# A change to a kernel

A Trainium2 kernel in Tile for eight cores. Each change is traced through the code before it is run; then its result is given, and at the end why.

## The inputs

From the reference program:

~~~python
D_MODEL = 1024
BATCH = 1
SEQ = 1024
DEPTH = 1
DEC_BATCH = 1
DEC_SEQ = 4096
PAST_LEN = 128
HEAD_DIM = 64
N_HEADS = 8
KV_HEADS = 2
GROUP = N_HEADS // KV_HEADS
D_ATTN = N_HEADS * HEAD_DIM
D_KV = KV_HEADS * HEAD_DIM
D_CONV = D_MODEL // 2
CONV_GROUPS = 8
D_MIX = D_ATTN + D_CONV
WINDOW = 128
BLOCK = 128
KEY_SPAN = BLOCK + 2 * WINDOW
CONV_K = 31
CONV_PAD = (CONV_K - 1) // 2
PROJ_WIDTH = D_ATTN + 2 * D_KV + D_ATTN + 2 * D_CONV + D_CONV
SPLITS = (D_ATTN, D_ATTN + D_KV, D_ATTN + 2 * D_KV, 2 * D_ATTN + 2 * D_KV,
          2 * D_ATTN + 2 * D_KV + 2 * D_CONV)
EPS = 1e-6
NEG = -1e30
kernel_name = "hymba_swa_conformer_encoder"
_drawn_inputs = setup_float32
def setup_float32(seed: int = 0) -> dict:
    key = jax.random.key(0)
    ks = jax.random.split(key, 12)
    f32 = jnp.float32
    x_prompt = jax.random.normal(ks[0], (BATCH, SEQ, D_MODEL), f32)
    x_sample = jax.random.normal(ks[1], (DEC_BATCH, DEC_SEQ, D_MODEL), f32)
    norm_g = 1.0 + 0.02 * jax.random.normal(ks[2], (DEPTH, D_MODEL), f32)
    w_in = jax.random.normal(ks[3], (DEPTH, D_MODEL, PROJ_WIDTH), f32) * D_MODEL ** -0.5
    attn_sink = 0.5 * jax.random.normal(ks[4], (DEPTH, N_HEADS), f32)
    dw_w = jax.random.normal(ks[5], (DEPTH, CONV_K, D_CONV), f32) * CONV_K ** -0.5
    dw_b = 0.02 * jax.random.normal(ks[6], (DEPTH, D_CONV), f32)
    conv_ln_g = 1.0 + 0.02 * jax.random.normal(ks[7], (DEPTH, D_CONV), f32)
    conv_ln_b = 0.02 * jax.random.normal(ks[8], (DEPTH, D_CONV), f32)
    w_out = jax.random.normal(ks[9], (DEPTH, D_MIX, D_MODEL), f32) * D_MIX ** -0.5
    final_g = 1.0 + 0.02 * jax.random.normal(ks[10], (D_MODEL,), f32)
    return {"x_prompt": x_prompt, "x_sample": x_sample, "norm_g": norm_g, "w_in": w_in,
            "attn_sink": attn_sink, "dw_w": dw_w, "dw_b": dw_b, "conv_ln_g": conv_ln_g,
            "conv_ln_b": conv_ln_b, "w_out": w_out, "final_g": final_g}
def setup_float32(seed=0):
    import zlib
    import numpy as np
    out = dict(_drawn_inputs(seed))
    spreads = {}
    factors = {'norm_g': 6.787,
     'attn_sink': 8.0,
     'dw_b': 18.662,
     'conv_ln_g': 34.932,
     'conv_ln_b': 35.617,
     'final_g': 8.497}
    for name, (base, spread) in spreads.items():
        noise = np.random.default_rng([zlib.crc32(name.encode()), seed]).standard_normal(out[name].shape)
        drawn = base * np.exp(spread * noise) if base else spread * noise
        out[name] = __import__('jax').numpy.asarray(drawn.astype(out[name].dtype))
    for name, factor in factors.items():
        out[name] = (out[name] * factor).astype(out[name].dtype)
    return out
def setup_inputs():
    return {k: jnp.asarray(v).astype(jnp.bfloat16) for k, v in setup_float32(0).items()}
~~~

## The kernel

This version passes the check below.

~~~python
import numpy as np
from concourse import bass, mybir
from concourse.libnrt import PhysicalAddress
from concourse.replica_groups import get_dma_mask_from_physical, logical_to_physical_core_id
BF = mybir.dt.bfloat16
F32 = mybir.dt.float32
ACT = mybir.ActivationFunctionType
ALU = mybir.AluOpType
D = 1024
NB = 5
T = NB * 128
EPS = 1e-6
SEG = (0, 544)
PADT = 704
GROUPS = [list(range(8))]
def input_shard_spec():
    ax = ("core_a", "core_b", "hbm")
    return {"x_prompt": (None, ax, None), "x_sample": (None, ax, None)}
def _tables():
    q = np.arange(128)[:, None]
    j = np.arange(384)[None, :]
    dist = np.abs(q - j + 128)
    far = np.where(dist <= 128, dist, 1e33).astype(np.float32)
    stack = (np.arange(128)[:, None] % 32 == np.arange(32)[None, :]).astype(np.float32)
    ident = np.eye(128, dtype=np.float32)
    edge = np.zeros((8, 2), np.float32)
    edge[0, 0] = 1e33
    edge[7, 1] = 1e33
    return ident, far, stack, edge
def kernel(tc, ins, outs):
    nc = tc.nc
    V, G, A, PE, SP = nc.vector, nc.gpsimd, nc.scalar, nc.tensor, nc.sync
    ident_np, far_np, stack_np, edge_np = _tables()
    ident_d = nc.inline_tensor(ident_np, "k_ident")
    far_d = nc.inline_tensor(far_np, "k_far")
    stack_d = nc.inline_tensor(stack_np, "k_stack")
    edge_d = nc.inline_tensor(edge_np, "k_edge")
    w_in = ins["w_in"][0]
    w_out_d = ins["w_out"][0]
    pid = nc.partition_id()
    from contextlib import ExitStack
    from itertools import chain, repeat
    with ExitStack() as top:
        a = top.enter_context(tc.sbuf_pool(name="a", bufs=1))
        ov = top.enter_context(tc.sbuf_pool(name="ov", bufs=1))
        wk = top.enter_context(tc.sbuf_pool(name="wk", bufs=2))
        psum = top.enter_context(tc.psum_pool(name="ps", bufs=2))
        top.enter_context(tc.manual_schedule(engines={nc.gpsimd.engine}))
        x = a.tile([128, NB, D], BF, name="x")
        mixT = a.tile([128, 8, T], BF, name="mixT")
        w_out = a.tile([128, 8, D], BF, name="w_out")
        fg = a.tile([128, D], BF, name="fg")
        ident = a.tile([128, 128], BF, name="ident")
        mhalf = a.tile([128, 8], F32, name="mhalf")
        gate = a.tile([128, 8, T], BF, name="gate")
        qT = a.tile([128, 4, T], BF, name="qT")
        kv = a.tile([128, 2, 9, 128], BF, name="kv")
        def over(shape, dt, name, offset):
            return ov.tile(shape, dt, name=name, offset=offset)
        h2 = over([128, 4, PADT], BF, "h2", 97792)
        hT = over([128, 8, T], BF, "hT", 75264)
        identf = over([128, 128], F32, "identf", 74752)
        kvr = over([128, 10, 768], BF, "kvr", 54272)
        her = over([128, 10, 256], BF, "her", 16384)
        V.memset(mixT[:, 0, 0:512], 0.0)
        dw = over([32, 512], BF, "dw", 72704)
        V.memset(dw[:], 0.0)
        A.dma_start(out=identf[:], in_=ident_d[:, :])
        ng = a.tile([128, 8], BF, name="ng")
        G.dma_start(out=ng[:], in_=ins["norm_g"][0].rearrange("(k p) -> p k", p=128))
        for tb in range(4):
            SP.dma_start(out=x[:, tb, :], in_=ins["x_sample"][0, tb * 128:(tb + 1) * 128, :])
        SP.dma_start(out=x[:, 4, :], in_=ins["x_prompt"][0])
        w = {}
        offs = {"kv": (512, 256, 16384), "u": (1280, 1024, 0), "ga": (768, 512, 37888), "q": (0, 512, 21504),
                "gc": (2304, 512, 46080)}
        for name, (c0, n, off) in offs.items():
            w[name] = over([128, 8, n], BF, "w_" + name, off)
        pieces = [("u", 512, 512, 2), ("u", 0, 512, 2), ("ga", 0, 512, 4),
                  ("gc", 0, 512, 8)]
        SP.dma_start(out=w["kv"][:], in_=w_in[:, 512:768].rearrange("(k p) n -> p k n", p=128))
        for k in (0, 4):
            SP.dma_start(out=w["q"][:, k:k + 4, :], in_=w_in[k * 128:(k + 4) * 128, 0:512].rearrange("(k p) n -> p k n", p=128))
        far = over([128, 384], F32, "far", 69632)
        SP.dma_start(out=far[:], in_=far_d[:, :])
        SP.dma_start(out=dw[0:31, :], in_=ins["dw_w"][0])
        prm = a.tile([128, 3, 4], BF, name="prm")
        for i, nm in enumerate(("dw_b", "conv_ln_g", "conv_ln_b")):
            SP.dma_start(out=prm[:, i, :], in_=ins[nm][0].rearrange("(b p) -> p b", p=128))
        sinkb = a.tile([128, 8], BF, name="sinkb")
        SP.dma_start(out=sinkb[:], in_=ins["attn_sink"][0:1, :].broadcast_to([128, 8]))
        stackf = a.tile([128, 32], F32, name="stackf")
        SP.dma_start(out=stackf[:], in_=stack_d[:, :])
        for name, h, m, kk in pieces:
            c0 = offs[name][0]
            for k in range(0, 8, kk):
                SP.dma_start(out=w[name][:, k:k + kk, h:h + m],
                             in_=w_in[k * 128:(k + kk) * 128, c0 + h:c0 + h + m].rearrange("(k p) n -> p k n", p=128))
        SP.dma_start(out=w_out[:], in_=w_out_d.rearrange("(k p) n -> p k n", p=128))
        V.memset(mhalf[:], -0.5)
        for s in (0, 9):
            V.memset(kvr[:, s, :], 0.0)
        V.memset(h2[:, :, 542:544], 0.0)
        V.memset(h2[:, :, 702:704], 0.0)
        he = a.tile([128, 4, 4, 16], BF, name="he")
        V.memset(he[:], 0.0)
        onesm = a.tile([128, 128], BF, name="onesm")
        V.memset(onesm[:], 1.0 / 512)
        ones1 = a.tile([128, 128], BF, name="ones1")
        V.memset(ones1[:], 1.0)
        V.tensor_copy(ident[:], identf[:])
        ident4 = a.tile([128, 128], BF, name="ident4")
        V.tensor_scalar(ident4[:], identf[:], 4.0, None, ALU.mult)
        ngf = a.tile([128, 8], F32, name="ngf")
        V.tensor_copy(ngf[:], ng[:])
        ss = a.tile([128, NB], F32, name="ss")
        rr = a.tile([128, NB], F32, name="rr")
        kp = psum.tile([128, 512], F32, name="kp", tag="s", bufs=3)
        vp = psum.tile([128, 512], F32, name="vp", tag="s", bufs=3)
        kvp = psum.tile([128, 2, 128], F32, name="kvp", tag="s", bufs=3)
        xn, tp = {}, {}
        def square(tb):
            junk = wk.tile([128, D], BF, name="junk", tag="t1")
            A.activation(junk[:], x[:, tb, :], ACT.Square, scale=1.0 / 32, accum_out=ss[:, tb:tb + 1])
            G.tensor_scalar(ss[:, tb:tb + 1], ss[:, tb:tb + 1], EPS, 0.0, ALU.add, ALU.add)
            G.tensor_tensor(rr[:, tb:tb + 1], ss[:, tb:tb + 1], mhalf[:, 0:1], ALU.pow)
        def normed(tb):
            xn[tb] = wk.tile([128, D], BF, name="xn", tag="t2")
            V.tensor_scalar(xn[tb][:], x[:, tb, :], rr[:, tb:tb + 1], None, ALU.mult)
            tp[tb] = psum.tile([128, 8, 128], BF, name="tp", tag="t")
            for k in range(8):
                PE.transpose(tp[tb][:, k, :], xn[tb][:, k * 128:(k + 1) * 128], ident[:])
        def moved(tb):
            tok = slice(tb * 128, (tb + 1) * 128)
            n = 8 if tb < 2 else 5
            V.tensor_tensor(hT[:, 0:n, tok], tp[tb][:, 0:n, :], ngf[:, 0:n].unsqueeze(2).broadcast_to([128, n, 128]),
                            ALU.mult)
            for k in range(n, 8):
                A.mul(hT[:, k, tok], tp[tb][:, k, :], ngf[:, k:k + 1])
        def keys(tb):
            tok = slice(tb * 128, (tb + 1) * 128)
            ko = kp[:, tok] if tb < 4 else kvp[:, 0, :]
            vo = vp[:, tok] if tb < 4 else kvp[:, 1, :]
            for k in range(8):
                PE.matmul(ko, w["kv"][:, k, 0:128], hT[:, k, tok], start=k == 0, stop=k == 7)
            for k in range(8):
                PE.matmul(vo, hT[:, k, tok], w["kv"][:, k, 128:256], start=k == 0, stop=k == 7)
        dve_order = ExitStack()
        dve_order.enter_context(tc.manual_schedule(engines={nc.vector.engine}))
        with tc.manual_schedule(engines={nc.tensor.engine}):
            for tb in range(NB):
                square(tb)
            warm = psum.tile([128, 512], F32, name="warm", tag="p", bufs=1)
            for _ in range(9):
                PE.matmul(warm[:], mixT[:, 0, 0:128], mixT[:, 0, 0:512], start=True, stop=True)
            normed(0)
            PE.matmul(warm[:], mixT[:, 0, 0:128], mixT[:, 0, 0:512], start=True, stop=True)
            normed(1)
            for _ in range(2):
                PE.matmul(warm[:], mixT[:, 0, 0:128], mixT[:, 0, 0:512], start=True, stop=True)
            for tb in range(NB):
                moved(tb)
                if tb + 2 < NB:
                    normed(tb + 2)
                keys(tb)
        wq2 = over([128, 8, 4, 2, 64], BF, "wq2", 29696)
        for g in range(2):
            V.tensor_copy(wq2[:, :, :, g, :], w["q"][:, :, g * 256:(g + 1) * 256].rearrange("p k (i n) -> p k i n", i=4))
        A.copy(kv[:, 0, 1:5, :].rearrange("p b t -> p (b t)"), kp[:])
        A.copy(kv[:, 1, 1:5, :].rearrange("p b t -> p (b t)"), vp[:])
        A.copy(kv[:, :, 7, :], kvp[:])
        kve = a.tile([128, 2, 3, 128], BF, name="kve")
        for e, s in enumerate((7, 4, 1)):
            V.tensor_copy(kve[:, :, e, :], kv[:, :, s, :])
        edge = a.tile([128, 2], F32, name="edge")
        G.dma_start(out=edge[:], in_=edge_d[bass.ds(pid, 1), :].broadcast_to([128, 2]))
        G.dma_start(out=fg[:], in_=ins["final_g"][None, :].broadcast_to([128, D]))
        bias = [over([128, 8, 384], BF, "bias0", 85504), over([128, 8, 384], BF, "bias1", 91648),
                over([128, 8, 384], BF, "bias2", 103424), over([128, 8, 384], BF, "bias3", 109568)]
        def build_bias(v):
            fv = far
            if v:
                fv = over([128, 384], F32, "farv%d" % v, 71168)
                G.tensor_copy(fv[:], far[:])
                if v & 1:
                    G.tensor_scalar(fv[:, 0:128], far[:, 0:128], edge[:, 0:1], 0.0, ALU.add, ALU.add)
                if v & 2:
                    G.tensor_scalar(fv[:, 256:384], far[:, 256:384], edge[:, 1:2], 0.0, ALU.add, ALU.add)
            for h in range(8):
                G.tensor_scalar(bias[v][:, h, :], fv[:], -(2.0 ** -(h + 1)), 0.0, ALU.mult, ALU.add)
        build_bias(0)
        with tc.collective(replica_groups=GROUPS, shared_outs=[kvr[:]], sems=1) as cc:
            inc = cc.remote_dma_broadcast_einops(kvr[:, 1:9, :], kve[:].rearrange("p a b c -> p (a b c)"),
                                                 remote_sem=cc.sems[0], repeat="R p f -> S p R f")
            cc.wait_inc(cc.sems[0], inc, acquire=[kvr[:]])
        prmf = a.tile([128, 3, 4], F32, name="prmf")
        hprm = a.tile([128, 3, 4], F32, name="hprm")
        sink = a.tile([128, 8], F32, name="sink")
        nsink = a.tile([128, 8], F32, name="nsink")
        stack = a.tile([128, 32], BF, name="stack")
        wst = a.tile([128, 16, 8], BF, name="wst")
        wc = a.tile([128, 128, 32], BF, name="wc")
        def params():
            V.tensor_copy(prmf[:], prm[:])
            V.tensor_scalar(hprm[:], prm[:], 0.5, None, ALU.mult)
            V.tensor_copy(sink[:], sinkb[:])
            V.tensor_scalar(nsink[:], sinkb[:], -1.0, None, ALU.mult)
            V.tensor_copy(stack[:], stackf[:])
            dwT = over([32, 16, 32], BF, "dwT", 73728)
            V.transpose(dwT[:].rearrange("p a b -> p (a b)"), dw[:])
            for j in range(4):
                V.tensor_scalar(wst[32 * j:32 * j + 32, :, :], dwT[:, :, j::4], 0.5, None, ALU.mult)
        def build_wc():
            G.tensor_tensor(wc[:], stack[:].unsqueeze(1).broadcast_to([128, 128, 32]),
                            wst[:].rearrange("p a k -> p (a k)").unsqueeze(2).broadcast_to([128, 128, 32]), ALU.mult)
        def banks(tags):
            while True:
                yield from tags
        def proj(wt, c0, big, small, late=False):
            for k in range(8):
                lhsT = wt[:, k, c0:c0 + 128]
                PE.matmul(big, lhsT, hT[:, k, 0:512], start=k == 0, stop=k == 7)
                if not late:
                    PE.matmul(small, lhsT, hT[:, k, 512:640], start=k == 0, stop=k == 7)
                yield
            if late:
                for k in range(8):
                    PE.matmul(small, wt[:, k, c0:c0 + 128], hT[:, k, 512:640], start=k == 0, stop=k == 7)
                yield
        BUFS = {"m": 2, "p": 1, "s": 3, "t": 2}
        def bank(tag):
            return psum.tile([128, 512], F32, name="bk_" + tag, tag=tag, bufs=BUFS[tag])
        def gates(nm, tags):
            o = 0 if nm == "ga" else 4
            for i in range(4):
                pb = bank(next(tags))
                for k in range(8):
                    PE.matmul(pb[:], w[nm][:, k, i * 128:(i + 1) * 128], hT[:, k, 0:512], start=k == 0, stop=k == 7)
                    yield
                tg = wk.tile([128, 512], BF, name="tg")
                A.activation(tg[:], pb[:], ACT.Tanh, scale=0.5)
                V.scalar_tensor_tensor(gate[:, o + i, 0:512], tg[:], 1.0, pb[:], ALU.add, ALU.mult)
            pp = bank("p")
            for i in range(4):
                for k in range(8):
                    PE.matmul(pp[:, i * 128:(i + 1) * 128], w[nm][:, k, i * 128:(i + 1) * 128], hT[:, k, 512:640],
                              start=k == 0, stop=k == 7)
                    if k % 4 == 3:
                        yield
            tg = wk.tile([128, 512], BF, name="tg")
            A.activation(tg[:], pp[:], ACT.Tanh, scale=0.5)
            V.scalar_tensor_tensor(gate[:, o:o + 4, 512:640], tg[:].rearrange("p (i t) -> p i t", i=4), 1.0,
                                   pp[:].rearrange("p (i t) -> p i t", i=4), ALU.add, ALU.mult)
        def drain(gen):
            for _ in gen:
                pass
        params()
        dve_order.close()
        def queries():
            qp = bank("p")
            for i in range(4):
                qb = bank("m")
                yield from proj(wq2[:].rearrange("p k i g n -> p k (i g n)"), i * 128, qb[:], qp[:, i * 128:(i + 1) * 128])
                A.mul(qT[:, i, 0:512], qb[:], 0.125)
            A.mul(qT[:, :, 512:640], qp[:].rearrange("p (i t) -> p i t", i=4), 0.125)
        done, ungated = set(), []
        bias_of = (bias[1], bias[0], bias[0], bias[2], bias[3])
        def attention(tb, fill):
            bt = bias_of[tb]
            fill = iter(fill) if isinstance(fill, tuple) else repeat(fill)
            s0 = tb if tb < 4 else 6
            tok = slice(tb * 128, (tb + 1) * 128)
            nm_ = wk.tile([128, 8], F32, name="nm_")
            sm = wk.tile([128, 8], F32, name="sm")
            av = wk.tile([128, 8, 64], F32, name="av", bufs=1)
            def scores(i):
                ps = []
                for g in range(2):
                    sp_ = psum.tile([128, 384], F32, name="sp_", tag="s", bufs=3)
                    PE.matmul(sp_[:], qT[64 * g:64 * g + 64, i, tok],
                              kv[64 * g:64 * g + 64, 0, s0:s0 + 3, :].rearrange("p a t -> p (a t)"),
                              start=True, stop=True)
                    ps.append(sp_)
                out = []
                for g in range(2):
                    h = 4 * g + i
                    V.tensor_tensor_reduce(ps[g][:], ps[g][:], bt[:, h, :], -1.0, nsink[:, h:h + 1],
                                           ALU.add, ALU.min, nm_[:, h:h + 1])
                    p = wk.tile([128, 384], BF, name="p", bufs=4)
                    A.activation(p[:], ps[g][:], ACT.Exp, bias=nm_[:, h:h + 1], scale=-1.0, accum_out=sm[:, h:h + 1])
                    out.append(p)
                return out
            nxt = scores(0)
            yield next(fill)
            for i in range(4):
                cur = nxt
                if i < 3:
                    nxt = scores(i + 1)
                yield next(fill)
                ptv = psum.tile([128, 512], F32, name="ptv", tag="t", bufs=2)
                pt = ptv[:].bitcast(BF)
                for g in range(2):
                    for kb in range(3):
                        c = (g * 3 + kb) * 128
                        PE.transpose(pt[:, c:c + 128], cur[g][:, kb * 128:(kb + 1) * 128], ident[:])
                pts = wk.tile([128, 2, 3, 128], BF, name="pts")
                (V.tensor_copy if i % 2 else A.copy)(pts[:].rearrange("p g k t -> p (g k t)"), pt[:, 0:768])
                yield next(fill)
                if i == 3:
                    es = wk.tile([128, 8], F32, name="es")
                    V.tensor_tensor(es[:], nm_[:], sink[:], ALU.add)
                    A.activation(es[:], es[:], ACT.Exp)
                    den = wk.tile([128, 8], F32, name="den")
                    V.tensor_tensor(den[:], es[:], sm[:], ALU.add)
                    V.tensor_scalar(den[:], den[:], 0.5, None, ALU.mult)
                    rd = wk.tile([128, 8], F32, name="rd")
                    V.reciprocal(rd[:], den[:])
                for g in range(2):
                    for kb in range(3):
                        PE.matmul(ptv[:, 384 + 64 * g:448 + 64 * g], pts[:, g, kb, :],
                                  kv[:, 1, s0 + kb, 64 * g:64 * g + 64], start=kb == 0, stop=kb == 2)
                A.copy(av[:, i::4, :], ptv[:, 384:512].rearrange("p (g d) -> p g d", g=2))
            ao = wk.tile([128, 8, 64], BF, name="ao")
            V.tensor_tensor(ao[:], av[:], rd[:].unsqueeze(2).broadcast_to([128, 8, 64]), ALU.mult)
            yield 2 * next(fill)
            aoT = psum.tile([128, 4, 128], BF, name="aoT", tag="t", bufs=2)
            for i in range(4):
                PE.transpose(aoT[:, i, :], ao[:].rearrange("p h d -> p (h d)")[:, i * 128:(i + 1) * 128], ident[:])
            if "ga" in done:
                V.tensor_tensor(mixT[:, 0:4, tok], aoT[:], gate[:, 0:4, tok], ALU.mult)
            else:
                V.tensor_copy(mixT[:, 0:4, tok], aoT[:])
                ungated.append(tok)
        hc = over([128, 4, T], BF, "hc", 97792)
        def conv_mm(pb, b, k, c):
            for q in range(4):
                PE.matmul(pb(slice(32 * q, 32 * q + 32)), wc[:, (4 * b + q) * 8 + k, :], st[:, b, q, c[0] + 4 * k:c[1] + 4 * k],
                          start=k == 0, stop=k == 7, tile_position=(0, 32 * q))
        def conv_a():
            for b in range(4):
                pb = bank("m")
                for k in range(8):
                    conv_mm(lambda r: pb[r, 0:384], b, k, (0, 384))
                    yield
                A.activation(hc[:, b, 0:384], pb[:, 0:384], ACT.Identity, bias=prmf[:, 0, b:b + 1])
        def conv_b():
            for b in range(4):
                pb = bank("m")
                for o, c in ((0, 384), (128, 544)):
                    for k in range(8):
                        conv_mm(lambda r: pb[r, o:o + 128], b, k, (c, c + 128))
                        if k % 2:
                            yield
                A.activation(hc[:, b, 384:640], pb[:, 0:256], ACT.Identity, bias=prmf[:, 0, b:b + 1])
        rbs = a.tile([128, T], BF, name="rbs")
        def conv_norm(c0, c1, waits):
            n = c1 - c0
            for _ in range(waits[0]):
                yield
            pn = bank("p")
            for b in range(4):
                PE.matmul(pn[:, 0:n], onesm[:], hc[:, b, c0:c1], start=b == 0, stop=b == 3)
            sq = over([128, 4, n], BF, "sq%d" % c0, 94208 if c0 else 37888)
            for b in range(4):
                V.tensor_tensor(hc[:, b, c0:c1], hc[:, b, c0:c1], pn[:, 0:n], ALU.subtract)
                (A.activation(sq[:, b, :], hc[:, b, c0:c1], ACT.Square) if b % 2 == 0 else
                 G.tensor_tensor(sq[:, b, :], hc[:, b, c0:c1], hc[:, b, c0:c1], ALU.mult))
            for _ in range(waits[1]):
                yield
            nb = n // 128
            for t in range(nb):
                for b in range(4):
                    PE.matmul(pn[:, n + t:n + t + 1], sq[:, b, t * 128:(t + 1) * 128], onesm[:, 0:1],
                              start=b == 0, stop=b == 3)
            ve = wk.tile([128, 8], F32, name="ve")
            V.tensor_scalar(ve[:, 0:nb], pn[:, n:n + nb], EPS, None, ALU.add)
            rs = wk.tile([128, 8], F32, name="rs")
            G.tensor_tensor(rs[:, 0:nb], ve[:, 0:nb], mhalf[:, 0:nb], ALU.pow)
            dg = wk.tile([128, 3, 128], BF, name="dg")
            for t in range(nb):
                V.tensor_scalar(dg[:, t, :], ident[:], rs[:, t:t + 1], None, ALU.mult)
            for _ in range(waits[2]):
                yield
            PE.matmul(pn[:, 0:n], ones1[:], dg[:, 0:nb, :].rearrange("p a t -> p (a t)"), start=True, stop=True)
            A.copy(rbs[:, c0:c1], pn[:, 0:n])
        def conv_out(t0, n):
            z0 = wk.tile([128, 4, n], BF, name="z0", tag="t1")
            tz = wk.tile([128, 4, n], BF, name="tz", tag="t2")
            V.tensor_tensor(z0[:], hc[:, :, t0:t0 + n], rbs[:, t0:t0 + n].unsqueeze(1).broadcast_to([128, 4, n]), ALU.mult)
            for b in range(4):
                A.activation(tz[:, b, :], z0[:, b, :], ACT.Tanh, scale=hprm[:, 1, b:b + 1], bias=hprm[:, 2, b:b + 1])
                V.tensor_scalar(z0[:, b, :], z0[:, b, :], prmf[:, 1, b:b + 1], prmf[:, 2, b:b + 1], ALU.mult, ALU.add)
            for b in (0, 2):
                (G if b else V).tensor_tensor(z0[:, b:b + 2, :], z0[:, b:b + 2, :], gate[:, 4 + b:6 + b, t0:t0 + n], ALU.mult)
                V.scalar_tensor_tensor(mixT[:, 4 + b:6 + b, t0:t0 + n], tz[:, b:b + 2, :], 1.0, z0[:, b:b + 2, :],
                                       ALU.add, ALU.mult)
        ev = {tb: (22528 + 14336 * n, "e%d" % tb) for n, tb in enumerate((1, 2, 0, 3, 4))}
        cnt = [0]
        P2P = (1, 2, 0, 4, 3)
        NEAR, FAR = (0, 64, 128), (0, 32, 64, 128)
        def along(g, h):
            for _ in g:
                next(h, None)
                yield 1
            drain(h)
        last = ExitStack()
        slots = {}
        def open_last():
            for tb in P2P:
                slots[tb] = over([128, 7, D], BF, ev[tb][1], ev[tb][0])
            slots["cc"] = last.enter_context(tc.collective(replica_groups=GROUPS,
                                                           shared_outs=[slots[tb][:] for tb in P2P], sems=5 * (len(NEAR) + len(FAR) - 2)))
        def send(tb, o):
            every, cc = slots[tb], slots["cc"]
            for arm in tc.SwitchCoreId([mybir.EngineType.Pool], n=128):
                rank = arm.logical % 8
                root = arm.logical - rank
                dst = [logical_to_physical_core_id(root + r, arm.node_id_4) for r in range(8)]
                to = PhysicalAddress.from_phys(dst[0], node_id=arm.node_id_4)
                masks = [get_dma_mask_from_physical(d, dst[0]) for d in dst]
                if rank == 0:
                    cc.wait_entry_barrier(synchronizes=[every[:]])
                for sem, rows, ranks in parts(tb):
                    if rank in ranks:
                        cc.remote_dma(every[rows, rank - 1, :], o[rows, :], remote_sem=cc.sems[sem], pid=to.pnc,
                                      routing_id=to.rid, dma_engine_mask=masks[rank])
                    if rank == 0:
                        cc.wait_inc(cc.sems[sem], sum(masks[r].bit_count() for r in ranks),
                                    acquire=[every[rows, ranks[0] - 1:ranks[-1], :]])
            return every
        def parts(tb):
            at = P2P.index(tb)
            cuts = [(r, a, b) for r, c in ((range(1, 4), NEAR), (range(4, 8), FAR)) for a, b in zip(c, c[1:])]
            return [(len(cuts) * at + n, slice(a, b), r) for n, (r, a, b) in enumerate(cuts)]
        def output(tb, tg=("m", "m"), step=1):
            n_ = cnt[0]
            cnt[0] += 1
            o = over([128, D], BF, "o%d" % tb, 109568 + 2048 * n_ if n_ < 3 else 103424 + 2048 * (n_ - 3))
            s2 = wk.tile([128, 4], F32, name="s2")
            ps = [bank(t) for t in tg]
            for n in range(2):
                PE.matmul(ps[n][:], ident4[:], x[:, tb, n * 512:(n + 1) * 512], start=True, stop=False)
                yield
            for k0 in (0, 4):
                for n in range(2):
                    for k in range(k0, k0 + 4):
                        PE.matmul(ps[n][:], mixT[:, k, tb * 128:(tb + 1) * 128], w_out[:, k, n * 512:(n + 1) * 512],
                                  start=False, stop=k == 7)
                        if k % step == step - 1:
                            yield
            for n in range(2):
                junk = wk.tile([128, 512], BF, name="junk2")
                A.activation(junk[:], ps[n][:], ACT.Square, scale=1.0 / 32, accum_out=s2[:, n:n + 1])
            G.tensor_scalar(s2[:, 2:3], s2[:, 0:1], s2[:, 1:2], 16 * EPS, ALU.add, ALU.add)
            G.tensor_tensor(s2[:, 3:4], s2[:, 2:3], mhalf[:, 0:1], ALU.pow)
            V.scalar_tensor_tensor(o[:, 0:512], ps[0][:], s2[:, 3:4], fg[:, 0:512], ALU.mult, ALU.mult)
            A.activation(o[:, 512:1024], ps[1][:], ACT.Copy, scale=s2[:, 3:4])
            V.tensor_tensor(o[:, 512:1024], o[:, 512:1024], fg[:, 512:1024], ALU.mult)
            if tb < 4:
                dst = outs[1][0].rearrange("(r b p) f -> b p r f", r=8, b=4)[tb]
            else:
                dst = outs[0][0].rearrange("(r p) f -> p r f", r=8)
            G.dma_start(out=dst[:, 0, :], in_=o[:], cond=pid == 0)
            every = send(tb, o)
            for _, rows, ranks in parts(tb):
                SP.dma_start(out=dst[rows, ranks[0]:ranks[-1] + 1, :], in_=every[rows, ranks[0] - 1:ranks[-1], :],
                             cond=pid == 0)
        def mix(main, filler):
            for n in main:
                for _ in range(n):
                    next(filler, None)
        def seq(*gens):
            for g in gens:
                for _ in g:
                    yield 1
        for s in (0, 9):
            V.memset(her[:, s, :], 0.0)
        def conv_in():
            for b in range(4):
                if b % 2 == 0:
                    pp = bank("p")
                    pv = pp[:].rearrange("p (b e t) -> p b e t", b=2, e=2)
                gb, vb = bank("m"), bank("m")
                yield from proj(w["u"], 512 + b * 128, gb[:], pv[:, b % 2, 0, :], b % 2 == 0)
                tg = wk.tile([128, 512], BF, name="tg")
                A.activation(tg[:], gb[:], ACT.Tanh, scale=0.5)
                yield from proj(w["u"], b * 128, vb[:], pv[:, b % 2, 1, :])
                V.scalar_tensor_tensor(h2[:, b, 15:527], tg[:], 1.0, vb[:], ALU.add, ALU.mult)
                if b % 2:
                    tg = wk.tile([128, 512], BF, name="tg")
                    tp_ = tg[:, 0:256].rearrange("p (b t) -> p b t", b=2)
                    A.activation(tp_, pv[:, :, 0, :], ACT.Tanh, scale=0.5)
                    V.scalar_tensor_tensor(h2[:, b - 1:b + 1, 559:687], tp_, 1.0, pv[:, :, 1, :], ALU.add, ALU.mult)
            for e, o in enumerate((559, 15, 687 - 15, 527 - 15)):
                V.tensor_copy(he[:, :, e, 0:15], h2[:, :, o:o + 15])
        top.enter_context(tc.manual_schedule(engines={nc.tensor.engine}))
        coll = ExitStack()
        cc = coll.enter_context(tc.collective(replica_groups=GROUPS, shared_outs=[her[:]], sems=1))
        build_bias(1)
        kvr6 = kvr[:].rearrange("p s (a e t) -> p s a e t", a=2, e=3)
        G.tensor_copy(kv[:, :, 0, :], kvr6[:, bass.ds(pid, 1), :, 1, :].squeeze(1))
        G.tensor_copy(kv[:, :, 6, :], kvr6[:, bass.ds(pid, 1), :, 0, :].squeeze(1))
        G.tensor_copy(kv[:, :, 5, :], kvr6[:, bass.ds(pid + 2, 1), :, 2, :].squeeze(1))
        G.tensor_copy(kv[:, :, 8, :], kvr6[:, bass.ds(pid + 2, 1), :, 0, :].squeeze(1))
        build_bias(3)
        build_bias(2)
        build_wc()
        st = over([128, 4, 4, PADT], BF, "st", 0)
        def exchange():
            inc = cc.remote_dma_broadcast_einops(her[:, 1:9, :], he[:].rearrange("p a b c -> p (a b c)"),
                                                 remote_sem=cc.sems[0], repeat="R p f -> S p R f")
            cc.wait_inc(cc.sems[0], inc, acquire=[her[:]])
            coll.close()
            her6 = her[:].rearrange("p s (b e t) -> p s b e t", b=4, e=4)
            G.tensor_copy(h2[:, :, 544:559], her6[:, bass.ds(pid, 1), :, 2, 0:15].squeeze(1))
            G.tensor_copy(h2[:, :, 0:15], her6[:, bass.ds(pid, 1), :, 3, 0:15].squeeze(1))
            G.tensor_copy(h2[:, :, 687:702], her6[:, bass.ds(pid + 2, 1), :, 0, 0:15].squeeze(1))
            G.tensor_copy(h2[:, :, 527:542], her6[:, bass.ds(pid + 2, 1), :, 1, 0:15].squeeze(1))
            for q in range(4):
                for j in range(4):
                    (SP if j % 2 else G).dma_start(out=st[32 * j:32 * j + 32, :, q, 0:PADT - 3],
                                                   in_=h2[32 * q:32 * q + 32, :, j:j + PADT - 3])
        def stream():
            yield from queries()
            yield from conv_in()
            exchange()
            yield from gates("ga", banks(("m",)))
            done.add("ga")
            for tok in ungated:
                G.tensor_tensor(mixT[:, 0:4, tok], mixT[:, 0:4, tok], gate[:, 0:4, tok], ALU.mult)
            yield from conv_a()
            yield from along(conv_b(), conv_norm(0, 384, (5, 14, 10)))
            yield from along(gates("gc", banks(("m",))), conv_norm(384, 640, (3, 11, 8)))
            conv_out(128, 256)
            open_last()
            yield from output(1, step=4)
            conv_out(0, 128)
            yield from output(2, ("p", "s"))
            conv_out(384, 256)
            yield from output(0)
            yield from output(4, ("s", "s"))
        f = stream()
        for _ in range(9):
            next(f)
        mix(chain(attention(1, (9, 6, 5, 5, 5, 4, 4, 3, 3, 3)), *(attention(tb, n) for tb, n in ((2, 5), (0, 5), (4, 7), (3, 5)))), f)
        drain(f)
        drain(output(3, ("t", "t")))
        last.close()
~~~

## The check

Each version is built for the chip and then run in the instruction-level simulator with its race detector on. The run must end, and the outputs must be finite and agree with the reference within bounds. A version can fail by a data race, a semaphore race, a deadlock, NaN or inf, wrong values, a read of memory that it has not written, or a refusal by the build. The simulator fills memory that was never written with NaN and refuses most reads of bytes that still belong to an earlier tile. Tile gives a tile its slot at its first write; tiles of one tag take their slots in the order in which the code first writes them, while other ready work may be reordered; a deadlock over slots is found when the kernel is built.

## Change 1, to the kernel above

~~~diff
--- before.py
+++ after.py
@@ -231,6 +231,9 @@
         def bank(tag):
             return psum.tile([128, 512], F32, name="bk_" + tag, tag=tag, bufs=BUFS[tag])
         def gates(nm, tags):
+            yield from gates_sample(nm, tags)
+            yield from gates_prompt(nm, "p", hT[:, :, 512:640])
+        def gates_sample(nm, tags):
             o = 0 if nm == "ga" else 4
             for i in range(4):
                 pb = bank(next(tags))
@@ -240,10 +243,12 @@
                 tg = wk.tile([128, 512], BF, name="tg")
                 A.activation(tg[:], pb[:], ACT.Tanh, scale=0.5)
                 V.scalar_tensor_tensor(gate[:, o + i, 0:512], tg[:], 1.0, pb[:], ALU.add, ALU.mult)
-            pp = bank("p")
+        def gates_prompt(nm, tag, hp):
+            o = 0 if nm == "ga" else 4
+            pp = bank(tag)
             for i in range(4):
                 for k in range(8):
-                    PE.matmul(pp[:, i * 128:(i + 1) * 128], w[nm][:, k, i * 128:(i + 1) * 128], hT[:, k, 512:640],
+                    PE.matmul(pp[:, i * 128:(i + 1) * 128], w[nm][:, k, i * 128:(i + 1) * 128], hp[:, k, :],
                               start=k == 0, stop=k == 7)
                     if k % 4 == 3:
                         yield
@@ -394,7 +399,7 @@
                 (G if b else V).tensor_tensor(z0[:, b:b + 2, :], z0[:, b:b + 2, :], gate[:, 4 + b:6 + b, t0:t0 + n], ALU.mult)
                 V.scalar_tensor_tensor(mixT[:, 4 + b:6 + b, t0:t0 + n], tz[:, b:b + 2, :], 1.0, z0[:, b:b + 2, :],
                                        ALU.add, ALU.mult)
-        ev = {tb: (22528 + 14336 * n, "e%d" % tb) for n, tb in enumerate((1, 2, 0, 3, 4))}
+        ev = {tb: (off, "e%d" % tb) for off, tb in ((0, 1), (14336, 2), (28672, 0), (54272, 3), (68608, 4))}
         cnt = [0]
         P2P = (1, 2, 0, 4, 3)
         NEAR, FAR = (0, 64, 128), (0, 32, 64, 128)
@@ -431,7 +436,8 @@
         def parts(tb):
             at = P2P.index(tb)
             cuts = [(r, a, b) for r, c in ((range(1, 4), NEAR), (range(4, 8), FAR)) for a, b in zip(c, c[1:])]
-            return [(len(cuts) * at + n, slice(a, b), r) for n, (r, a, b) in enumerate(cuts)]
+            order = (0, 2, 1, 3, 4) if at < 2 else range(5)
+            return [(len(cuts) * at + n, slice(a, b), r) for n, (r, a, b) in ((n, cuts[n]) for n in order)]
         def output(tb, tg=("m", "m"), step=1):
             n_ = cnt[0]
             cnt[0] += 1
@@ -526,16 +532,19 @@
             exchange()
             yield from gates("ga", banks(("m",)))
             done.add("ga")
+            hTp = over([128, 8, 128], BF, "hTp", 43008)
+            G.tensor_copy(hTp[:], hT[:, :, 512:640])
             for tok in ungated:
                 G.tensor_tensor(mixT[:, 0:4, tok], mixT[:, 0:4, tok], gate[:, 0:4, tok], ALU.mult)
             yield from conv_a()
             yield from along(conv_b(), conv_norm(0, 384, (5, 14, 10)))
-            yield from along(gates("gc", banks(("m",))), conv_norm(384, 640, (3, 11, 8)))
+            yield from along(gates_sample("gc", banks(("m",))), conv_norm(384, 640, (3, 11, 8)))
             conv_out(128, 256)
             open_last()
             yield from output(1, step=4)
             conv_out(0, 128)
             yield from output(2, ("p", "s"))
+            yield from gates_prompt("gc", "m", hTp)
             conv_out(384, 256)
             yield from output(0)
             yield from output(4, ("s", "s"))
~~~

### Trace

1. The hunks in order.
 - `gates` splits into `gates_sample` (tag from `tags`, `hT[:, :, 0:512]`) and `gates_prompt` (tag as argument, moving operand `hp`). Both write `gate`.
 - `ev` gets new offsets for the five receive slots in pool `ov`.
 - `parts` lists its cuts in another order for `at < 2`; this touches the semaphore indices.
 - The stream adds `hTp` at 43008, written by `G.tensor_copy`. It replaces `gates("gc", ...)` by `gates_sample` and calls `gates_prompt("gc", "m", hTp)` after `output(2)`.

2. Split of `gates`. For "ga", `gates` yields 4*8 times from the sample part and 4*2 from the prompt part, 40 in all as before, with `hp = hT[:, :, 512:640]`, so `hp[:, k, :]` names the same bytes. `o` is recomputed in both functions (0 or 4). In the prompt bank the four groups i=0..3 go to columns 0, 128, 256 and 384 of one 2 KiB bank, each run to k=7 before the next begins. A later `start` clears the bits but not the data of the finished groups, as the Trainium skill's PSUM page says, so the sums stand.

3. Byte map of `ov`: st 0–22528; w_u 0–16384; w_kv 16384–20480; her 16384–21504; w_q 21504–29696; wq2 29696–37888; w_ga 37888–46080; w_gc 46080–54272; kvr 54272–69632; far to 71168; farv to 72704; dw, dwT and identf to 75264; hT 75264–85504; bias0 to 91648; bias1 to 97792; h2/hc from 97792; bias2 103424–109568; bias3 109568–115712.
 One slot is 7*1024*2 = 14336 bytes. The new slots are tb1 0–14336, tb2 14336–28672, tb0 28672–43008, tb3 54272–68608 and tb4 68608–82944. `hTp` is 8*128*2 = 2048 bytes, 43008–45056.

4. Does any slot cover bytes still to be read? After `open_last()`, `gates_prompt` still reads w_gc (46080–54272) and hTp (43008–45056). tb0 ends exactly at 43008 and tb3 begins exactly at 54272, so both stay clear. sq0 (37888–40960) lies under tb0, but its last read is in `conv_norm(0, 384, ...)`, drained inside the `along` before. sq384 (94208–96256) is under no slot.

5. The slots' former owners. tb1 and tb2 cover st, last read by `conv_b`, and her, w_u, w_kv and w_q, which end earlier. tb0 covers part of w_q, wq2 (`queries`) and w_ga. tb3 covers kvr, read by the four early Pool copies. tb4 covers the kvr tail, far, the farv tiles, dw, dwT, identf and 7680 bytes of hT. hT's last readers are `gates_sample("gc")` and the hTp copy, both written ahead of `open_last()`. The old prompt gate would have read hT no later than that either; the moved one reads `hTp[:, k, :]` and so does not touch tb4. No later reader of a covered tile is found.

6. `hTp` itself. `G.tensor_copy(hTp[:], hT[:, :, 512:640])` is SBUF to SBUF, legal for GpSimd, with shapes [128, 8, 128] on both sides and bf16 throughout. hT is complete from `moved(0..4)`. Its place lies inside w_ga, whose last reader is the PE work of `gates("ga")`, all emitted just before. Could Pool, kept in written order, block PE here? The copy waits on PE work that needs only earlier Pool work (such as the kv halos), so no cycle. Core k of the GpSimd reads and writes its own partitions, so no cross-core dependency arises. The PE readers come later under the same name.

7. Timing of the filler. Stream yields: queries 32, conv_in 17+16+17+16 = 66 (98), ga 40 (138), conv_a 32 (170), conv_b 32 (202), gc sample 32 (234; formerly 242 with the prompt), output(1) 6 (240), output(2) 18 (258), prompt 8 (266), output(0) 18 (284), output(4) 18 (302). Totals from 266 onward agree with the old ones.
 Consumption: 9, then attention(1) 50 (59), attention(2) 55 (114), attention(0) 55 (169), attention(4) 77 (246), attention(3) 55 (301).
 `conv_norm(384, 640, (3, 11, 8))` needs 22 yields and gets 32, so it ends within `gates_sample`.

8. Output(1) and output(2) come 8 steps earlier. Do their `o` tiles at 109568 and 111616 now precede bias3's last read? attention(4) starts at 169; its scores fall at 169, 176, 190 and 204. Output(1) writes `o` at step 241, output(2) at 259. Both are after 204. The bias2 overlay belongs to the fourth and fifth outputs, whose places are unchanged. mixT for tb1 and tb2 is written by attention that ended at 59 and 114 and gated at step 139.

9. Tag "s", 3 bufs. Output(2)'s second bank is first written at step 242 and last read by instructions emitted at 259. attention(3) emits scores at 246 and 251, four tiles, inside that window; the next pair is at 261. Does PE, in fixed order, stick? The held bank leaves two slots. Each scores pair is released by the `V.tensor_tensor_reduce` and the exp emitted with it, which need no later matmul, so the second pair can follow. Formerly the bank was written at 250, with scores at 251 and 261 inside its span, also four tiles. If slots went strictly in rotation both orders would stick; the language describes slots taken from a free pool, so the new placement holds.

10. Tags "p" and "m". "p" has one buffer: pn of `conv_norm(384, ...)` is copied out about step 225, before output(2) takes "p" at 241; the intervening gate bank is gone. "m": output(1) is read out at 241, then `gates_prompt` takes one of two at 259, then output(0) takes two at 267 and following. The prompt bank's readers, Tanh and the DVE multiply, are emitted before output(0). No wait points forward.

11. Readers of the late gate. `gates_prompt` writes `gate[:, 4:8, 512:640]`; `conv_out(128, 256)` and `conv_out(0, 128)` read tokens below 384, and `conv_out(384, 256)`, emitted after it, is the first to read 512 and up. The value is written before the read.

12. `parts`. cuts are n=0 and 1 for ranks 1–3, n=2, 3 and 4 for ranks 4–7. Order (0, 2, 1, 3, 4) keeps the pair n with cuts[n], so semaphore 5*at+n still belongs to the same rows and ranks. For at=1 the indices are 5, 7, 6, 8, 9; the maximum over all is 24 of 25. Ranks 1–3 still issue 0 then 1, ranks 4–7 issue 2, 3, 4. Rank 0 only waits in another order, on distinct semaphores, for the same bit counts. The SP stores use the same list. No new cycle or shared increment.

13. Remote writes against st. A peer may reach `send(1)` while core 0 still reads st, now under tb1. The order rests on the collective entered with all five slots in `shared_outs`; the sender's side of its entry handshake lies in the builder, unprinted, and the Trainium skill does not say. The old tb4 slot likewise lay over late-read hT, and the declared slots carry the dependency on st.

14. Weighing. No fault is established. The riskiest new access is `gates_prompt("gc", "m", hTp)` after the slots open; it closes by offsets 43008 and 54272, which leave hTp and w_gc untouched, and by the copy before `open_last()`. The remaining doubt is the remote handshake over st and the slot order of "s". The forecast is a pass.

Verdict before the run: it passes the check (chance of passing: 85 in 100).

### Result

The version passed the check.

## Why change 1 passed

A near version deadlocked:

~~~text
concourse.bass_interp.DeadlockException: Deadlock detected!
Tile e2_1835 (needed by I-1839, InstRemoteDMABroadcastHostgenTriggerAnt from kernel.py::416) is waiting for a slot of tag 'offset=36864 bytes=14336 bufs=1 align_bytes=32' of pool 'ov' (bufs=1); live tiles on the bytes of that tag's free slots: w_gc_144.
Tile e0_1836 (needed by I-1839, InstRemoteDMABroadcastHostgenTriggerAnt from kernel.py::416) is waiting for a slot of tag 'offset=51200 bytes=14336 bufs=1 align_bytes=32' of pool 'ov' (bufs=1); live tiles on the bytes of that tag's free slots: w_gc_144.
[cut]
~~~

From that version to this one:

~~~diff
--- before.py
+++ after.py
@@ -233,5 +233,5 @@
         def gates(nm, tags):
             yield from gates_sample(nm, tags)
-            yield from gates_prompt(nm, "p")
+            yield from gates_prompt(nm, "p", hT[:, :, 512:640])
         def gates_sample(nm, tags):
             o = 0 if nm == "ga" else 4
@@ -244,10 +244,10 @@
                 A.activation(tg[:], pb[:], ACT.Tanh, scale=0.5)
                 V.scalar_tensor_tensor(gate[:, o + i, 0:512], tg[:], 1.0, pb[:], ALU.add, ALU.mult)
-        def gates_prompt(nm, tag):
+        def gates_prompt(nm, tag, hp):
             o = 0 if nm == "ga" else 4
             pp = bank(tag)
             for i in range(4):
                 for k in range(8):
-                    PE.matmul(pp[:, i * 128:(i + 1) * 128], w[nm][:, k, i * 128:(i + 1) * 128], hT[:, k, 512:640],
+                    PE.matmul(pp[:, i * 128:(i + 1) * 128], w[nm][:, k, i * 128:(i + 1) * 128], hp[:, k, :],
                               start=k == 0, stop=k == 7)
                     if k % 4 == 3:
@@ -400,5 +400,5 @@
                 V.scalar_tensor_tensor(mixT[:, 4 + b:6 + b, t0:t0 + n], tz[:, b:b + 2, :], 1.0, z0[:, b:b + 2, :],
                                        ALU.add, ALU.mult)
-        ev = {tb: (22528 + 14336 * n, "e%d" % tb) for n, tb in enumerate((1, 2, 0, 3, 4))}
+        ev = {tb: (off, "e%d" % tb) for off, tb in ((0, 1), (14336, 2), (28672, 0), (54272, 3), (68608, 4))}
         cnt = [0]
         P2P = (1, 2, 0, 4, 3)
@@ -533,4 +533,6 @@
             yield from gates("ga", banks(("m",)))
             done.add("ga")
+            hTp = over([128, 8, 128], BF, "hTp", 43008)
+            G.tensor_copy(hTp[:], hT[:, :, 512:640])
             for tok in ungated:
                 G.tensor_tensor(mixT[:, 0:4, tok], mixT[:, 0:4, tok], gate[:, 0:4, tok], ALU.mult)
@@ -543,7 +545,7 @@
             conv_out(0, 128)
             yield from output(2, ("p", "s"))
+            yield from gates_prompt("gc", "m", hTp)
+            conv_out(384, 256)
             yield from output(0)
-            yield from gates_prompt("gc", "p")
-            conv_out(384, 256)
             yield from output(4, ("s", "s"))
         f = stream()
~~~

The riskiest point is the late prompt gate. `gates_prompt("gc", "m", hTp)` still reads `w["gc"]` after `open_last()`, whose collective declares all five receive slots in pool `ov` as `shared_outs`. `w_gc` lies at 46080 to 54272.

The near version kept `ev` at `22528 + 14336 * n`. That puts e2 at 36864 to 51200 and e0 at 51200 to 65536, both over `w_gc`. Its message says so: both tiles wait for a slot with `w_gc_144` live, needed by the trigger I-1839. By the diff's line numbers, line 416 is the `tc.collective` entry in `open_last()`, not a send. The gate's matmuls were written after `output(0)`, so `w_gc` was still to be read by work that follows the trigger waiting on it. Likely these close the cycle through Pool's fixed order; the rest of the message is cut.

The new `ev` line removes the overlap: e0 is 28672 to 43008 and e3 is 54272 to 68608, so `w_gc` sits in the gap. e4, 68608 to 82944, does cover part of hT (75264 to 85504). The copy `G.tensor_copy(hTp[:], hT[:, :, 512:640])` at 43008 to 45056 moves the gate's other operand out first, so hT's last readers precede `open_last()`. The rule, from the message, is that a tile gets no slot while a live tile holds its bytes.

On a chip. No chip run of this version is shown, and a pass in the simulator leaves that open.

The trace in hindsight. The forecast was right. Step 4 decided it, with step 5 for hT: nothing read by the late gate lies under a slot.

The counts of step 7 stand. "conv_in 17+16+17+16 = 66": each b runs `proj` twice at 8 yields, and `late` adds one yield for b = 0 and 2. "output(1) 6": two yields plus four at `step=4` make 6. "output(2) 18" stands too.

The totals therefore stand: ga ends at 138, the gc sample at 234. Steps 8, 9 and 10 rest on those totals, and "gated at step 139" holds.

Step 12's "Rank 0 only waits in another order" is inexact. `cc.wait_inc` here only declares the count and holds no engine; the later reads of the acquired rows, which are the SP stores, wait for it. Its conclusion is not affected.

The build of this version settles the doubt about "s"; the pass settles the one about the handshake for the simulator only.

To carry over. When work is moved behind the entry of a collective whose receive slots overlay an offset-placed pool, list every operand that the moved work still reads and check that its bytes lie under none of those slots, or are copied out before.
